# A change to a kernel

A Trainium2 kernel in raw Bass. Each change is traced through the code before it is run; then its result is given, and at the end why.

## The inputs

From the reference program:

~~~python
D_MODEL = 1024
BATCH = 1
SEQ = 256
DEPTH = 2
GRID_W = 64
CTX_LEN = 256
N_EVEN = (DEPTH + 1) // 2
N_ODD = DEPTH // 2
C_HYENA = D_MODEL // 2
C_NA = D_MODEL - C_HYENA
NA_HEAD_DIM = 32
NA_HEADS = C_NA // NA_HEAD_DIM
NA_WIN_R = 8
NA_WIN_C = 16
NA_QB = 16
NA_BAND = NA_QB + NA_WIN_C
HYENA_ORDER = 2
HYENA_SHORT = 3
HYENA_EMB = 33
HYENA_BANDS = (HYENA_EMB - 1) // 2
HYENA_FILTER_HID = 64
HYENA_FAST_DECAY = 0.3
HYENA_SLOW_DECAY = 1.5
HYENA_TARGET = 1e-2
F_GROUPS = 4
D_FF = 2816
N_EXPERTS = 8
TOP_K = 2
D_FF_EXPERT = 3584
N_MOD = 6
EPS = 1e-6
NEG_INF = -1e30
N_MIXERS = 2
N_RET = (DEPTH + 1) // 2
N_S5 = DEPTH // 2
RET_HEADS = 4
RET_DK = D_MODEL // RET_HEADS
RET_DV = 2 * RET_DK
RET_QK = RET_HEADS * RET_DK
RET_V = RET_HEADS * RET_DV
RET_PROJ = 2 * RET_QK + 2 * RET_V
RET_CHUNK = 128
ROPE_BASE = 10000.0
S5_GROUP = 16
S5_GROUPS = D_MODEL // S5_GROUP
S5_STATE = 64
DT_MIN = 1e-3
DT_MAX = 1e-1
CONV_W = 3
_drawn_inputs = setup_inputs
def setup_inputs(seed=0):
    out = dict(first_inputs(seed))
    for name, value in second_inputs(seed + 1).items():
        if name != "x":
            out[name + "_2"] = value
    return out
def setup_inputs(seed=0):
    import zlib
    import numpy as np
    out = dict(_drawn_inputs(seed))
    spreads = {}
    factors = {'hy_f_b1': 2.96,
     'hy_f_b2': 3.605,
     'na_rpb': 4.767,
     's5_lam_re_2': 64.0,
     's5_log_dt_2': 120.672,
     's5_b_re_2': 192.016,
     's5_b_im_2': 23.382,
     's5_c_re_2': 172.856,
     's5_c_im_2': 25.269,
     'ffn_conv_b_2': 5.171,
     'final_norm_g_2': 22.693,
     'hy_f_freq': 3.258,
     's5_lam_im_2': 5.511,
     'hy_short_b': 2.702,
     'b_router': 2.708}
    for name, (base, spread) in spreads.items():
        noise = np.random.default_rng([zlib.crc32(name.encode()), seed]).standard_normal(out[name].shape)
        drawn = base * np.exp(spread * noise) if base else spread * noise
        out[name] = __import__('jax').numpy.asarray(drawn.astype(out[name].dtype))
    for name, factor in factors.items():
        out[name] = (out[name] * factor).astype(out[name].dtype)
    return out
~~~

## The kernel

This version passes the check below. Parts that the changes do not touch are left out, as marked.

~~~python
import math
from contextlib import ExitStack
import numpy as np
import concourse.bass as bass
from concourse import mybir
F32 = mybir.dt.float32
F32R = mybir.dt.float32r
I32 = mybir.dt.int32
U32 = mybir.dt.uint32
ACT = mybir.ActivationFunctionType
ALU = mybir.AluOpType
AX = mybir.AxisListType
P = 128
D = 1024
KD = D // P
SEQ = 256
TT = SEQ // P
# ... lines 18 to 21 left out
CH = 512
# ... lines 23 to 26 left out
GRID_W = 64
GRID_R = SEQ // GRID_W
WIN_R, WIN_C = 8, 16
RPB_R, RPB_C = 2 * WIN_R - 1, 2 * WIN_C - 1
HEADS = 16
HEAD_DIM = 32
# ... lines 33 to 53 left out
    def step(self, ins, sem=None):
        sem = sem or self.own
        self.n[sem.name] = self.n.get(sem.name, 0) + 1
        ins.then_inc(sem, 1)
        return sem, self.n[sem.name]
    def link(self, ins, sem=None):
# ... lines 60 to 70 left out
        self.earlier, self.done_earlier = earlier, done_earlier
        self.first = {}
        for i, it in enumerate(items):
# ... lines 74 to 97 left out
def build(nc, A, out):
    with ExitStack() as ctx:
# ... lines 100 to 102 left out
        def sem(name):
            if name not in sems:
                sems[name] = ctx.enter_context(nc.semaphore(name))
            return sems[name]
# ... lines 107 to 158 left out
        ident = sb("ident", [P, P])
# ... lines 160 to 166 left out
        PS = [ctx.enter_context(nc.psum_tensor(f"bank{i}", [P, BANK], F32)) for i in range(8)]
# ... lines 168 to 180 left out
        def bank(i, a=None):
            return PS[i][:, :] if a is None else PS[i][:, :].rearrange("p (a b) -> p a b", a=a)
        def over(ap, n):
            return ap.unsqueeze(1).to_broadcast([ap.shape[0], n, ap.shape[1]])
        def along(ap, n):
            return ap.unsqueeze(2).to_broadcast([ap.shape[0], ap.shape[1], n])
        short_w = vec[:, 24:60].rearrange("p (t m) -> p t m", t=3)
        short_b = vec[:, 60:72]
        skip = vec[:, 72:80]
        lam_re, lam_im, log_dt, s5_d = vec[:, 80:112], vec[:, 112:144], vec[:, 144:176], vec[:, 176:184]
        conv_w = [vec[:, 184 + 66 * l:250 + 66 * l].rearrange("p (t m) -> p t m", t=3) for l in range(2)]
        conv_b = [vec[:, 316 + 22 * l:338 + 22 * l] for l in range(2)]
        ss, std, rinv = small[:, 126:130], small[:, 2:4], small[:, 4:6]
        csil = small[:, 6:30]
        sk_rn = small[:, 30:38]
        rsum, rsum_inv = small[:, 38:70], small[:, 70:102]
        mx = small[:, 102:104]
        bn6 = small[:, 104:116].rearrange("p (t s) -> p t s", t=2)
        bn2 = small[:, 116:120].rearrange("p (t s) -> p t s", t=2)
        gstd, grstd = small[:, 120:122], small[:, 122:124]
        std_ctx, rinv_ctx = small[:, 130:132], small[:, 132:134]
        pick_row = small[:, 134:136]
        def ada_part(i):
            return AD[:, D * i:D * (i + 1)]
        ZC = at(0, HY_CHUNKS, SEQ)
        ACX = at(0, D)
        GX = at(2 * D, D)
        QT = at(3072, 4, SEQ)
        KT = at(4096, 4, SEQ)
        KCT = at(5120, 4, SEQ)
        V = at(6144, TT, CH)
        VC = at(7168, TT, CH)
        FW3 = at(3072, 4 * CH, parts=HY_HID)
        FEATS = at(5120, SEQ, parts=HY_EMB)
        FW1 = at(5376, HY_HID, parts=HY_EMB)
        FW2 = at(5440, HY_HID, parts=HY_HID)
        FV = at(5504, 4, parts=HY_HID)
        FA = [at(5632 + 256 * i, SEQ, parts=HY_HID) for i in range(5)]
        YT = at(8192, KD, SEQ)
        CX = at(8192, TT, D)
        HCT = at(8192, KD, SEQ)
        KS = at(10240, 2, 4, CH)
        ABS = AD[:, 2 * D:6 * D].rearrange("p (o t d n) -> p o t d n", o=2, t=TT, d=2)
        DFTF = at(14336, TT, 2 * SEQ)
        IDFT = at(15360, 4, SEQ)
        FH = at(16384, TT, 4, CH)
        DFTB = at(20480, TT, 2 * SEQ)
        DEC = at(21504, TT, CH)
        BIA = [at(off, 4, GRID_R, GRID_W) for off in (16384, 17408, 18432, 19456, 13312, 14336, 15360, 20480)]
        WIN = at(21568, GRID_W)
        NS = [at(10240 + 512 * i, 512) for i in range(2)]
        NP = [at(11264 + 512 * i, 512) for i in range(2)]
# ... lines 233 to 238 stand in the diff
        HYT = [at(20544 + 512 * i, CH) for i in range(2)]
        XT_MIX = at(18496, BANK)
        NFT = at(21632, CH)
        eps = small[:, 124:125]
        HID = at(0, FF_CHUNKS, SEQ)
        SIL = [at(5632 + 512 * i, 2, SEQ) for i in range(2)]
        XT = at(6656, BANK)
        GC = [at(7168 + 512 * i, 2, SEQ) for i in range(2)]
        SPREADS = [(0, 0), "ctx", (0, 1), (0, 2), (1, 0), (1, 1), (1, 2), (2, 0), (2, 1), (2, 2), (3, 0), (3, 1), (3, 2)]
        BY_ACT = ((2, 0), (3, 1), (3, 2))
        def spread_at(which):
            return SPREADS.index(which) + 1
        def mod_evacs(which):
            n = spread_at(which)
            alone = sum(w in BY_ACT for w in SPREADS[:n])
            return 2 * n + 2 * alone, 2 * (n - alone)
        def mod_row(a, g):
            return MODR[:, g, :] if a < 3 else G[:, BANK * (g % 2):BANK * (g % 2) + BANK]
        FOD = at(8192, TT, 2 * SEQ)
        FOL = at(9216, 2, TT, SEQ)
        FAB = at(10240, TT, 4, 2 * SEQ)
        FYT = at(14336, KD, SEQ)
        def bcast(row):
            return row.partition_broadcast(P)
        NORM = {n: i for i, n in enumerate(["hy", "ctx", "ffn", "four", "moe", "fin0", "ret", "cf0", "s5", "cf1", "fin1"])}
        TURN = {n: i for i, n in enumerate(["hy", "ctx", "ffn", "four", "moe", "ret", "cf0", "s5", "cf1"])}
        GB_LOADS = {n: i for i, n in enumerate(["hy", "ctx", "ffn", "four", "moe", "fin0", "fin1"])}
        RET_TILES = 2 * RET_HEADS
        HID_FFN, HID_CF = 0, [FF // 256, 2 * (FF // 256)]
        GAIN_USES = {"ffn": 2, "four": 3, "moe": 4, "fin0": 5, "fin1": 9}
        def parts(name, at_byte, off, *shape):
            return nc.alloc_sbuf_tensor_at(name, [P, *shape], F32R, offset=at_byte + 4 * off)
        E8 = EXPERTS
        NARROW, WIDE, EXTRA = 64, P, 32
        FULL = WIDE + EXTRA
        MAX_ROUNDS = E8 + SEQ * 2 // (FULL + 1)
        COLS = MAX_ROUNDS + 1
        NEXT = 2 * COLS
        CAND = 2 * E8
        SPLIT = 4
        HALF = TILE // 2
        WH = [parts(f"w_high{i}", arena_at, HALF * i, HALF) for i in range(SPLIT)]
        WL = [parts(f"w_low{i}", arena_at, HALF * (SPLIT + i), HALF) for i in range(SPLIT)]
        MHTH = [parts(f"hidden_high{i}", arena_at, 8192 + 512 * i, 4, P) for i in range(2)]
        MHTL = [parts(f"hidden_low{i}", arena_at, 9216 + 512 * i, 4, P) for i in range(2)]
        MHTN = [at(10240 + 256 * i, 2, P) for i in range(2)]
        MHTX = [at(10752 + P * i, P) for i in range(2)]
        XGF = at(11008, KD, NARROW)
        XGX = at(11520, KD, EXTRA)
        XGH = parts("tokens_high", ad_at, 0, KD, P)
        XGL = parts("tokens_low", ad_at, D, KD, P)
# ... lines 290 to 386 left out
        def moe_tensor(pe, mod_rows):
# ... lines 388 to 398 left out
            pe.wait_ge(sem("modr_ready"), 7)
            pe.matmul(PS[4][:, 0:1], ident[:, :], ones[:, 0:1], start=True, stop=True).then_inc(sem("w_used"), USED_FREE)
            pe.matmul(PS[4][:, 1:2], ident[:, :], ones[:, 0:1], start=True, stop=True).then_inc(sem("tile_used"), RING)
# ... lines 402 to 407 left out
            def turn_gates():
                for i, pg in enumerate((PGW, PGN)):
                    for t in range(TT):
                        mm = pe.transpose(PS[3][:, SEQ * i + P * t:SEQ * i + P * t + P], pg[:, t, :], ident[:, :])
# ... lines 412 to 415 left out
            pe.wait_ge(sem("modr_ready"), 8)
# ... lines 417 to 419 left out
            def narrow(g):
                pe.wait_ge(sem("xg_low"), g + 1)
                for c in range(MOE_STEPS):
# ... lines 423 to 438 left out
                    if 1 <= c <= MOE_CHUNKS:
# ... lines 440 to 444 left out
                        for b in range(2):
                            o = SEQ * ((c - 1) % 2) + P * b
                            mm = pe.transpose(PS[7][:, o:o + P], MS[(c - 1) % 2][:, P * b:P * b + P], ident[:, :])
# ... lines 448 to 479 left out
            def wide(g, j):
# ... lines 481 to 519 left out
                for t in range(TT):
                    mm = pe.transpose(PS[3][:, SEQ + P * t:SEQ + P * t + P], PGX[:, t, :], ident[:, :])
                mm.then_inc(sem("extra_gathered"), 1)
                pe.wait_ge(sem("extra_x"), j + 1)
                for c in range(MOE_STEPS):
# ... lines 525 to 532 left out
                    if 1 <= c <= MOE_CHUNKS:
# ... lines 534 to 538 left out
                        pe.transpose(PS[3][:, P:2 * P], MSX[(c - 1) % 2], ident[:, :])
                        for q in range(4):
                            mm = pe.transpose(PS[7][:, P * q:P * q + P], MS[(c - 1) % 2][:, P * q:P * q + P], ident[:, :])
# ... lines 542 to 571 left out
            pe.matmul(PS[2][:, 0:1], ident[:, :], ones[:, 0:1], start=True, stop=True).then_inc(sem("moe_done"), 1)
            pe.wait_ge(sem("moe_added"), 1)
        def moe_scalar(act, ch):
# ... lines 575 to 577 left out
            def tokens_high():
                for i in range(2):
                    act.activation(XGF[:, 4 * i:4 * i + 4, :], bank(i, 4)[:, :, 0:NARROW], ACT.Copy)
                for i in range(2):
                    ins = act.activation(XGH[:, 4 * i:4 * i + 4, :], bank(i, 4), ACT.Copy)
# ... lines 583 to 595 left out
            def narrow(g):
                now, after = experts_of(g)
                i = 0
                for c in range(MOE_STEPS):
# ... lines 600 to 611 left out
                    if 1 <= c <= MOE_CHUNKS:
# ... lines 613 to 616 left out
                        act.activation(MHTN[(c - 1) % 2], PS[7][:, o:o + SEQ].rearrange("p (b n) -> p b n", b=2), ACT.Copy)\
# ... lines 618 to 621 left out
            def wide(g, j):
                now, after = experts_of(g)
                def split(kind, c, first=0, last=4):
                    for q in range(first, last):
# ... lines 626 to 631 left out
                        act.activation(WH[half % SPLIT][:, :], slot(moe_first + i)[:, HALF * (half % 2):HALF * (half % 2) + HALF], ACT.Copy)\
# ... lines 633 to 642 left out
                def hidden_high(c):
                    if 1 <= c <= MOE_CHUNKS:
# ... lines 645 to 648 left out
                        act.activation(MHTX[(c - 1) % 2], PS[3][:, P:2 * P], ACT.Copy)
                        act.activation(MHTH[(c - 1) % 2][:, :, :], bank(7, 4), ACT.Copy).then_inc(sem("hid_high"), 1)
                act.wait_ge(sem("extra_gathered"), 2 * j + 1)
                act.activation(XGX, PS[1][:, 0:SEQ].rearrange("p (k n) -> p k n", k=KD), ACT.Copy).then_inc(sem("extra_x"), 1)
# ... lines 653 to 674 left out
            act.activation(GT1[:, 0, :], M8[:, 0, :], ACT.Copy).then_inc(sem("ring_free"), 1)
# ... lines 676 to 885 left out
        def s5_step(i):
            t, pair = divmod(i, S5_PAIRS)
            return t, pair // 2, pair % 2, 2 * pair
# ... lines 889 to 933 left out
        def ret_turn_evac(act, ch, h):
            for t in range(TT):
                act.wait_ge(sem("ret_turned"), 2 * h + t + 1)
                ch.step(act.activation(OTT[:, 4 * h:4 * h + 4, P * t:P * t + P], bank(4 + t, 4), ACT.Copy), sem("ott_ready"))
# ... lines 938 to 947 left out
        def s5_vector(dve, ch, tt, ts, stt, to_period, gain_of, scale_shift, turn_evac, mod_ready, mod_here):
            link = ch.link
            mag, ar, ai, nr, den, fr, fi, t0, t1 = (SP[:, i, :] for i in range(3, 12))
            gain_of("s5", "scale", ada_part(1))
# ... lines 952 to 985 left out
            stt(CFI, CTMP[0], -1.0, CFI, ALU.mult, ALU.subtract, sem("s5_c"))
            tt(CFR, CFR, CTMP[1], ALU.subtract, sem("s5_c"))
            ts(NCFR, CFR, -1.0, None, ALU.mult, s=sem("s5_c"))
            def skip_term(g):
# ... lines 990 to 993 left out
                stt(SU, UT[:, q, P * t:P * t + P], s5_d[:, q:q + 1], PS[2 + g % 2][:, 0:P], ALU.mult, ALU.add, sem("s5_du"))
# ... lines 995 to 1034 left out
            gain_of("cf1", "scale", ada_part(4))
# ... lines 1036 to 1072 left out
        def _(pool):
# ... lines 1074 to 1077 left out
            pool.dma_start(ident[:, :], A["t_ident"]).then_inc(sem("ident_landed"), 16)
# ... lines 1079 to 1092 left out
            def bias_load(gi):
                t, h0 = gi // 4, 4 * (gi % 4)
                for rr in range(2):
                    for h in range(4):
                        off = ((h0 + h) * RPB_R + WIN_R - 1 - (2 * t + rr)) * RPB_C + WIN_C - GRID_W
                        src = bass.AP(A["na_rpb"].tensor, off, [[1, GRID_W], [RPB_C, GRID_R], [1, GRID_W]])
# ... lines 1099 to 1127 left out
        def _(pe):
            def turn(name, b=0):
                i = TURN[name]
                for t in range(TT):
                    pe.wait_ge(sem("norm_h"), 2 * i + t + 1)
                    for half in range(2):
                        for q in range(4):
                            k = 4 * half + q
                            mm = pe.transpose(PS[b + 2 * t + half][:, P * q:P * q + P], H[:, t, P * k:P * k + P], ident[:, :])
# ... lines 1137 to 1149 left out
            def mod_spread(a, g, which, b=0):
                pe.wait_ge(sem("modr_ready"), 3 * a + g + 1)
# ... lines 1152 to 1282 left out
            pe.wait_ge(sem("abs_sum"), 2)
            pe.wait_ge(sem("pool_filled"), 3)
            turned("ctx")
            for o in range(2):
                for c in range(4):
                    mm = pe.matmul(PS[6][:, 4 * o + c:4 * o + c + 1], ABS[:, o, 0, 0, P * c:P * c + P], ones[:, 0:1], start=True, stop=True)
            mm.then_inc(sem("filter_out"), 1)
            base = sa.first["q_in"]
            for j in range(2):
                sa.need(pe, base + j)
                columns(sa, base + j, 4 + j, HT).then_inc(sa.done, 1)
            base = sa.first["k_in"]
            for j in range(2):
                if j:
                    pe.wait_ge(sem("zc_ready"), 6)
                else:
                    pe.wait_ge(sem("filter_ready"), 12)
                sa.need(pe, base + j)
                columns(sa, base + j, 6 if j == 0 else 0, HT)
                columns(sa, base + j, 7 if j == 0 else 1, HCT).then_inc(sa.done, 1)
            base = sa.first["v_in"]
            pe.wait_ge(sem("qkv_ready"), 2)
            for h in range(2):
                sa.need(pe, base + h)
                w = cols_of(base + h, 4)
                for s in range(4):
                    src = HT if s < 2 else HCT
                    for k in range(4):
                        mm = pe.matmul(bank(2 + s), src[:, 4 * h + k, P * (s % 2):P * (s % 2) + P], w[:, k, :],
                                       start=h + k == 0, stop=h == 1 and k == 3)
                mm.then_inc(sa.done, 1)
            pe.wait_ge(sem("idft_landed"), 16)
            for o in range(2):
                if o == 0:
                    pe.wait_ge(sem("zc_ready"), 6)
                    pe.wait_ge(sem("qkv_ready"), 10)
                else:
                    pe.wait_ge(sem("hy_out"), 4)
                for t in range(TT):
                    for c in range(4):
                        mm = pe.transpose(PS[t][:, P * c:P * c + P], ZC[:, c, P * t:P * t + P], ident[:, :])
                    mm.then_inc(sem("hy_turned"), 1)
                pe.wait_ge(sem("hy_vt"), 2 * (o + 1))
                for i in range(4):
                    for t in range(TT):
                        mm = pe.matmul(bank(2 + i), DFTF[:, t, P * i:P * i + P], VT[:, t, :], start=t == 0, stop=t == 1)
                mm.then_inc(sem("hy_spec"), 1)
                mod_rows(sa, 0, 1 + o, 0, KD, 1)
                pe.wait_ge(sem("hy_prod"), o + 1)
                for c in range(4):
                    for i in range(4):
                        mm = pe.matmul(PS[6 + c // 2][:, SEQ * (c % 2):SEQ * (c % 2) + SEQ], YF[:, i, P * c:P * c + P], IDFT[:, i, :],
# ... lines 1335 to 1348 stand in the diff
                for kc in range(4):
                    v = V if kc < 2 else VC
                    mm = pe.matmul(PS[4 + t][32 * (h % 4):32 * (h % 4) + 32, P * (h // 4):P * (h // 4) + P],
                                   v[:, kc % 2, 32 * h:32 * h + 32], NPT[it % 2][:, kc, :], start=kc == 0, stop=kc == 3)
                mm.then_inc(sem("na_out"), 1)
# ... lines 1354 to 1366 stand in the diff
                for kc in range(4):
                    mm = pe.transpose(PS[2 + it % 2][:, P * kc:P * kc + P], NP[it % 2][:, P * kc:P * kc + P], ident[:, :])
# ... lines 1369 to 1376 stand in the diff
            pe.wait_ge(sem("yt_na"), 2)
            def second_spread(j):
                if j == 2:
                    mod_taken((0, 1))
                    mod_spread(0, 2, 0)
            def rows_behind(st, a, g, addition):
                pe.wait_ge(sem("x_part"), 3 * addition + 1)
                mod_rows(st, a, g, 0, KD, 4)
            rows_out(sa, "mix", lambda k: YT[:, k, :], 4, second_spread)
            rows_behind(sa, 1, 0, 0)
            mod_taken((0, 2))
            turn("ffn")
            turned("ffn")
            gated_ffn(sa, "ffn_up", "ffn_down", HID_FFN, lambda: mod_spread(1, 0, 0, 4))
            rows_behind(sa, 1, 1, 1)
            turn("four")
            turned("four")
            pe.wait_ge(sem("four_landed"), 32)
            for t in range(TT):
                for g in range(4):
                    b = 4 * t + g
                    if b == 4:
                        pe.wait_ge(sem("modr_ready"), 5)
                    for k in range(2):
                        mm = pe.matmul(bank(b), HT[:, 2 * g + k, P * t:P * t + P], FOD[:, k, :], start=k == 0, stop=k == 1)
                    mm.then_inc(sem("four_feat"), 1)
            pe.wait_ge(sem("four_ab_act"), 3)
            mod_rows(sa, 1, 2, 0, KD, 4)
            pe.wait_ge(sem("four_ab_act"), 4)
            pe.wait_ge(sem("four_ab_dve"), 4)
            for f in range(KD):
                if f == 2:
                    pe.wait_ge(sem("modr_ready"), 6)
                    mod_spread(1, 1, 0, 4)
                if f == 6:
                    mod_taken((1, 1))
                    mod_spread(1, 2, 0, 4)
                g, half = f // 2, f % 2
                for s in range(4):
                    t, im = s % 2, s // 2
                    mm = pe.matmul(PS[f // 2][:, SEQ * half:SEQ * half + SEQ],
                                   FAB[:, t, g, SEQ * im + P * half:SEQ * im + P * half + P], FOL[:, im, t, :],
                                   start=s == 0, stop=s == 3)
                if half:
                    mm.then_inc(sem("four_feat"), 1)
            mod_taken((1, 2))
            rows_out(sa, "four", lambda k: FYT[:, k, :], 4, lambda j: pe.wait_ge(sem("four_ab_act"), j + 5))
            rows_behind(sa, 2, 0, 2)
            turn("moe")
            turned("moe")
            moe_tensor(pe, mod_rows)
            mod_spread(2, 0, 1)
            mod_taken((2, 0))
            turn("ret")
            turned("ret")
# ... lines 1432 to 1471 left out
            def ret_turn(h):
                pe.wait_ge(sem("ret_gated"), 2 * (h + 1))
                for t in range(TT):
                    if h >= 1:
                        pe.wait_ge(sem("ott_ready"), 2 * (h - 1) + t + 1)
                    elif t == 1:
                        pe.wait_ge(sem("modr_ready"), 9)
                    for q in range(4):
                        mm = pe.transpose(PS[4 + t][:, P * q:P * q + P], SG[:, t, h, P * q:P * q + P], ident[:, :])
# ... lines 1481 to 1581 left out
        def _(act):
            ch = Chain(act, sem("act_chain"))
            def input_stats(x, landed, scratch, deviation):
                act.wait_ge(sem(landed), 16)
                for t in range(TT):
                    ch.link(act.activation(scratch[:, t, :], x[:, t, :], ACT.Square, accum_out=ss[:, t:t + 1]))
                    ch.step(act.activation(deviation[:, t:t + 1], ss[:, t:t + 1], ACT.Sqrt, scale=1.0 / D, bias=eps), sem("norm_std"))
            def mod_evac(which, first, b=0):
                act.wait_ge(sem("mod_spread"), spread_at(which))
                for j in range(4 if which in BY_ACT else 2):
                    ch.step(act.activation(first[:, BANK * j:BANK * (j + 1)], bank(b + j), ACT.Copy), sem("mod_act"))
            def norm_stats(x, count=None, addition=None):
                ch.step(act.activation(ss[:, 2:3], eps, ACT.Sqrt))
                for t in range(TT):
# ... lines 1596 to 1600 left out
                    ch.step(act.activation(std[:, t:t + 1], ss[:, t:t + 1], ACT.Sqrt, scale=1.0 / D, bias=eps), sem("norm_std"))
            def turn_evac(name, dst, b=0):
                i = TURN[name]
                for t in range(TT):
                    act.wait_ge(sem("norm_turned"), 4 * i + 2 * t + 1)
                    ch.step(act.activation(dst[:, 0:4, P * t:P * t + P], bank(b + 2 * t, 4), ACT.Copy), sem("ht_act"))
            def tokens_high(part):
                for side in ("ht_act", "ht_dve"):
                    act.wait_ge(sem(side), 2 * (TURN[TURN_OF[part]] + 1))
                for h in range(2):
                    act.activation(HT_HIGH[part][:, 4 * h:4 * h + 4, :], HT[:, 4 * h:4 * h + 4, :], ACT.Copy).then_inc(sem("ht_high"), 1)
            def weights_high(st, part, halves, room):
                base = st.first[part]
                for n, tile, q in halves:
# ... lines 1615 to 1618 left out
                    act.activation(high_of(part, n), slot(base + tile)[:, HALF * q:HALF * q + HALF], ACT.Copy).then_inc(sem("up_high"), 1)
            def gated_ffn(st, up, hid_base, conv=None, spread=None):
                def hidden_high(j):
                    act.wait_ge(sem("hid_taken"), hid_base + j + 1)
                    act.activation(HID_HIGH[:, 2 * j:2 * j + 2, :], SIL[j % 2], ACT.Copy).then_inc(sem("hid_top"), 1)
                base = st.first[up]
                for j in range(FF // 256):
# ... lines 1626 to 1645 left out
                    else:
                        for m in range(2):
                            ch.step(act.activation(GC[j % 2][:, m, :], PS[b][:, SEQ * m:SEQ * m + SEQ], ACT.Identity,
                                                   scale=conv_w[conv][:, 2, 2 * j + m:2 * j + m + 1],
# ... lines 1650 to 1659 left out
            rows = A["b_ada"][0:1, :].rearrange("o (g j n) -> o g j n", g=ADA_GROUPS, j=4)
            for j in range(4):
                for r in range(2):
                    act.dma_start(MODR[32 * j + r:32 * j + r + 1, :, :], rows[:, :, j, :]).then_inc(sem("bias_landed"), 16)
            act.wait_ge(sem("front_ready"), 1)
            act.wait_ge(sem("vec_landed"), 16)
            ch.step(act.activation(csil, vec[:, 0:24], ACT.Silu), sem("c_silu"))
            for l in range(2):
                act.wait_ge(sem("filter_ready"), l + 1)
                ch.step(act.activation(FA[3 + l], FA[2], ACT.Sin), sem("filter_sin"))
            input_stats(X, "x_landed", H, std)
            act.wait_ge(sem("filter_ready"), 11)
            for o in range(2):
                fo = FH.rearrange("p t o n -> p t (o n)")[:, :, 2 * CH * o:2 * CH * (o + 1)]
                ch.step(act.activation(ABS[:, o].rearrange("p t d n -> p t (d n)"), fo, ACT.Abs), sem("filter_sin"))
            for i in range(4):
                act.wait_ge(sem("ks_done"), i + 1)
                ch.step(act.activation(KS[:, 0, i, :], bank(4 + i), ACT.Copy), sem("ks_ready"))
            input_stats(CX, "ctx_landed", HT[:, :, :].rearrange("p a b -> p (a b)").rearrange("p (t d) -> p t d", t=TT), std_ctx)
            mod_evac((0, 0), ada_part(0))
            mod_evac("ctx", ACX)
            turn_evac("hy", HT)
            for i in range(4, 8):
                act.wait_ge(sem("ks_done"), i + 1)
                ch.step(act.activation(KS[:, 1, i % 4, :], bank(i), ACT.Copy), sem("ks_ready"))
            turn_evac("ctx", HCT, 4)
            base = sa.first["hy_in"]
            for j in range(6):
                sa.wait_done(act, base + j)
                if j == 0:
                    act.wait_ge(sem("norm_h"), 4)
                for m in range(2):
                    c = 2 * j + m
                    ch.step(act.activation(ZC[:, c, :], PS[j % 4][:, SEQ * m:SEQ * m + SEQ], ACT.Identity,
                                           scale=short_w[:, 1, c:c + 1], bias=short_b[:, c:c + 1]), sem("zc_tap"))
            base = sa.first["q_in"]
            for j in range(2):
                sa.wait_done(act, base + j)
                for m in range(2):
                    src = PS[4 + j][:, SEQ * m:SEQ * m + SEQ].rearrange("p (r c) -> p r c", c=GRID_W)
                    dst = QT[:, 2 * j + m, :].rearrange("p (r c) -> p r c", c=GRID_W)[:, :, ::-1]
                    ins = act.activation(dst, src, ACT.Copy)
                ch.step(ins, sem("qkv_ready"))
            base = sa.first["k_in"]
            for j in range(2):
                sa.wait_done(act, base + j)
                for s, dst in enumerate((KT, KCT)):
                    ch.step(act.activation(dst[:, 2 * j:2 * j + 2, :], bank((6 if j == 0 else 0) + s, 2), ACT.Copy), sem("qkv_ready"))
            sa.wait_done(act, sa.first["v_in"] + 1)
            for s in range(4):
                ch.step(act.activation((V if s < 2 else VC)[:, s % 2, :], bank(2 + s), ACT.Copy), sem("qkv_ready"))
            for o in range(2):
# ... lines 1712 to 1739 stand in the diff
            turn_evac("ffn", HT)
            gated_ffn(sa, "ffn_up", HID_FFN, spread=(1, 0))
            norm_stats(X, 2, 1)
            turn_evac("four", HT)
            for i in range(0, 8, 2):
                act.wait_ge(sem("four_feat"), i + 1)
                ch.step(act.activation(FAB[:, i // 4, i % 4, :], bank(i), ACT.Copy), sem("four_ab_act"))
            for f in range(4):
                if f in (1, 3):
                    mod_evac((1, 1 + f // 2), ada_part(2 + 2 * (f // 2)), 4)
                act.wait_ge(sem("four_feat"), f + 9)
                ch.step(act.activation(FYT[:, 2 * f:2 * f + 2, :], bank(f, 2), ACT.Copy), sem("four_ab_act"))
            norm_stats(X, 3, 2)
            turn_evac("moe", HT)
            moe_scalar(act, ch)
            act.wait_ge(sem("moe_added"), 1)
            norm_stats(X)
            mod_evac((2, 0), AD[:, 0:2 * D])
            norm_stats(X, 4)
            turn_evac("ret", HT)
            tokens_high("ret_qk")
            weights_high(sbm, "ret_qk", ret_halves(2, 4), 4)
            act.wait_ge(sem("ret_arg"), 1)
            ch.step(act.activation(RSIN, RANG[2], ACT.Sin), sem("ret_table"))
            act.wait_ge(sem("ret_arg"), 2)
            ch.step(act.activation(RCOS, RANG[3], ACT.Sin), sem("ret_table"))
            weights_high(sbm, "ret_qk", ret_halves(4, 5), 4)
            mod_evac((2, 1), ada_part(2), 4)
            weights_high(sbm, "ret_qk", ret_halves(5, RET_TILES + 1), 4)
            base = sbm.first["ret_vg"]
            for n in range(8):
                weights_high(sbm, "ret_qk", ret_halves(RET_TILES + 2 * n + 1, min(RET_TILES + 2 * n + 3, RET_TILES + 16)), 4)
                sbm.wait_done(act, base + 2 * n + 1)
                for t in range(TT):
                    dst = (RV if n < 4 else SG)[:, t, n % 4, :]
                    ch.step(act.activation(dst, bank(2 + 2 * (n % 2) + t), ACT.Copy if n < 4 else ACT.Silu), sem("vg_ready"))
            for h in range(RET_HEADS):
                act.wait_ge(sem("ret_var"), h + 1)
                ch.step(act.activation(gstd, bn2[:, :, 1], ACT.Sqrt, bias=eps), sem("ret_std"))
                if h >= 1:
                    ret_turn_evac(act, ch, h - 1)
            ret_turn_evac(act, ch, RET_HEADS - 1)
            mod_evac((2, 2), ada_part(4))
            norm_stats(X, 5, 3)
            turn_evac("cf0", HT)
            gated_ffn(sbm, "cf_up0", HID_CF[0], 0, (3, 0))
            ch.step(act.activation(SP[:, 0, :], log_dt, ACT.Exp), sem("s5_dt"))
            act.wait_ge(sem("s5_arg"), 1)
            ch.step(act.activation(SP[:, 3, :], SP[:, 2, :], ACT.Exp), sem("s5_trig"))
            ch.step(act.activation(EK[:, 1], EA[:, 2], ACT.Sin), sem("s5_trig"))
            ch.step(act.activation(EK[:, 0], EA[:, 3], ACT.Sin), sem("s5_trig"))
# ... lines 1791 to 1793 left out
            for j in range(4):
                sbm.wait_done(act, base + j)
                ch.step(act.activation(UT[:, 2 * j:2 * j + 2, :], bank(4 + j, 2), ACT.Copy), sem("s5_u"))
# ... lines 1797 to 1817 left out
        def _(dve):
# ... lines 1819 to 1827 left out
            def stt(out, a, sc, b, op0, op1, s=None):
                link(dve.scalar_tensor_tensor(out=out, in0=a, scalar=sc, in1=b, op0=op0, op1=op1), s)
            def to_period(dst, x, tmp, quarter, s):
# ... lines 1831 to 1833 left out
                stt(dst, tmp, -PI_A, x, ALU.mult, ALU.add)
                stt(dst, tmp, -PI_B, dst, ALU.mult, ALU.add)
                stt(dst, tmp, -PI_C, dst, ALU.mult, ALU.add)
# ... lines 1837 to 1839 left out
            def gain_of(name, gain, scale):
                if gain == "load":
                    dve.wait_ge(sem("gain_landed"), 16 * (GB_LOADS[name] + 1))
                    stt(G[:, :], scale, 1.0, G[:, :], ALU.add, ALU.mult)
                else:
                    ts(G[:, :], scale, 1.0, None, ALU.add)
# ... lines 1846 to 1848 left out
            def scale_shift(name, x, shift, gain=G[:, :], dev=std, inv=rinv):
                for t in range(TT):
# ... lines 1851 to 1853 left out
                    stt(H[:, t, :], x[:, t, :], inv[:, t:t + 1], gain, ALU.mult, ALU.mult, sem("gain_used") if t == TT - 1 else None)
# ... lines 1855 to 1860 left out
            def mod_ready(st, a, g, b):
                st.wait_done(dve, st.first[f"ada{a}_{g}"] + KD - 1)
                dve.wait_ge(*((sem("mod_bias"), (192, 384, 448 if g == 0 else 576)[a - 1]) if a else (sem("bias_landed"), 128)))
                tt(mod_row(a, g), mod_row(a, g), bank(b), ALU.add, sem("modr_ready"))
# ... lines 1865 to 1870 left out
            def mod_gain(g, gain):
                dve.wait_ge(sem("mod_spread"), g + 1)
                for j in range(2):
                    c = slice(BANK * j, BANK * (j + 1))
                    stt(gain[:, c], bank(2 + j), 1.0, gain[:, c], ALU.add, ALU.mult, sem("mod_dve"))
# ... lines 1876 to 1898 left out
            def gated_ffn(st, up, hid_base, conv=None, spread=None):
# ... lines 1900 to 1905 left out
                for j in range(FF // 256):
# ... lines 1907 to 1920 left out
                    if conv is not None:
                        k = (FF // 256) * conv + j
                        dve.wait_ge(sem("conv_tap"), 2 * k + 2)
                        for m in range(2):
                            c = 2 * j + m
                            g, o = GC[j % 2][:, m, :], SEQ * m
                            stt(g[:, 2:SEQ], PS[b][:, o:o + SEQ - 2], conv_w[conv][:, 0, c:c + 1], g[:, 2:SEQ], ALU.mult, ALU.add)
                            stt(g[:, 1:SEQ], PS[b][:, o:o + SEQ - 1], conv_w[conv][:, 1, c:c + 1], g[:, 1:SEQ], ALU.mult, ALU.add,
# ... lines 1929 to 1944 left out
            def pick_rows(i, r):
                link(dve.tensor_reduce(pick_row[:, i:i + 1], ident[:, :].rearrange("p (q r) -> p r q", r=32)[:, r, :], AX.X, ALU.add))
# ... lines 1947 to 1973 left out
            scale_shift("ctx", CX, ACX, GX, std_ctx, rinv_ctx)
            turn_evac("ctx", HCT, 4)
            pick_rows(1, 2)
            base = sa.first["hy_in"]
            for j in range(6):
                dve.wait_ge(sem("zc_tap"), 2 * j + 2)
                for m in range(2):
                    c, o = 2 * j + m, SEQ * m
                    stt(ZC[:, c, 1:SEQ], PS[j % 4][:, o:o + SEQ - 1], short_w[:, 0, c:c + 1], ZC[:, c, 1:SEQ], ALU.mult, ALU.add)
                    stt(ZC[:, c, 0:SEQ - 1], PS[j % 4][:, o + 1:o + SEQ], short_w[:, 2, c:c + 1], ZC[:, c, 0:SEQ - 1], ALU.mult, ALU.add,
                        sem("zc_ready") if m else None)
            dve.wait_ge(sem("filter_out"), 11)
            ts(sk_rn, PS[6][:, 0:8], EPS, None, ALU.add, s=sem("filter_ready"))
            link(dve.reciprocal(sk_rn, sk_rn))
            T4 = HYT
            for o in range(2):
                dve.wait_ge(sem("hy_spec"), o + 1)
                if o:
                    dve.wait_ge(sem("hy_conv"), 4)
                for f in range(2):
                    ur, ui, kr, ki = bank(2 + f), bank(4 + f), KS[:, o, f, :], KS[:, o, 2 + f, :]
                    tt(YF[:, f, :], ur, kr, ALU.mult)
                    tt(T4[0], ui, ki, ALU.mult)
                    tt(YF[:, 2 + f, :], ur, ki, ALU.mult)
                    tt(T4[1], ui, kr, ALU.mult)
                    tt(YF[:, f, :], YF[:, f, :], T4[0], ALU.subtract)
                    tt(YF[:, 2 + f, :], YF[:, 2 + f, :], T4[1], ALU.add)
                tt(YF[0:1, 0, :], PS[2][0:1, :], KS[0:1, o, 0, :], ALU.mult)
                tt(YF[0:1, 2, :], PS[4][0:1, :], KS[0:1, o, 2, :], ALU.mult, sem("hy_prod"))
                mod_ready(sa, 0, 1 + o, 1)
                for c in range(4):
                    dve.wait_ge(sem("hy_conv"), 4 * o + 2 * (c // 2) + 2)
                    y = PS[6 + c // 2][:, SEQ * (c % 2):SEQ * (c % 2) + SEQ]
                    tmp = T4[c % 2][:, 0:SEQ]
                    ts(tmp, y, sk_rn[:, 4 * o + c:4 * o + c + 1], None, ALU.mult)
                    stt(tmp, ZC[:, c, :], skip[:, 4 * o + c:4 * o + c + 1], tmp, ALU.mult, ALU.add)
                    tt((YT if o else ZC)[:, c, :], ZC[:, 4 * (o + 1) + c, :], tmp, ALU.mult, sem("hy_out"))
            def row_factors(t):
                dve.wait_ge(sem("na_exp"), HEADS * (t + 1))
                link(dve.reciprocal(rsum_inv[:, HEADS * t:HEADS * t + HEADS], rsum[:, HEADS * t:HEADS * t + HEADS]))
                if t:
                    dve.wait_ge(sem("na_o_turned"), t)
                link(dve.tensor_copy(NFT.rearrange("p (h d) -> p h d", d=HEAD_DIM),
                                     along(rsum_inv[:, HEADS * t:HEADS * t + HEADS], HEAD_DIM)), sem("na_norm"))
            def head_outputs(t):
                dve.wait_ge(sem("na_out"), HEADS * (t + 1))
                dve.wait_ge(sem("na_factor"), t + 1)
                tt(YT[:, 4:8, P * t:P * t + P], bank(4 + t, 4), NF[:, t], ALU.mult, sem("yt_na"))
            for it in range(TT * HEADS):
                gi = it // 4
                dve.wait_ge(sem("na_scores"), it + 1)
# ... lines 2025 to 2039 stand in the diff
            mod_here((0, 2))
            gain_of("ffn", "load", ada_part(4))
            add_to_x(0, sa, sa.first["mix"] + 3, ada_part(2), XT_MIX)
            scale_shift("ffn", X, ada_part(3))
            turn_evac("ffn", HT)
            gated_ffn(sa, "ffn_up", HID_FFN, spread=(1, 0))
            mod_here((1, 0))
            add_to_x(1, sa, sa.first["ffn_down"] + FF // 256 - 1, ada_part(5), XT)
            gain_of("four", "load", ada_part(1))
            scale_shift("four", X, ada_part(0))
            turn_evac("four", HT)
            mod_ready(sa, 1, 1, 4)
            for i in range(1, 8, 2):
                dve.wait_ge(sem("four_feat"), i + 1)
                link(dve.tensor_copy(FAB[:, i // 4, i % 4, :], bank(i)), sem("four_ab_dve"))
            mod_ready(sa, 1, 2, 4)
            mod_evac((1, 1), ada_part(3), 4)
            mod_evac((1, 2), ada_part(5), 4)
            mod_here((1, 2))
            gain_of("moe", "load", ada_part(4))
            add_to_x(2, sa, sa.first["four"] + 3, ada_part(2), XT)
            scale_shift("moe", X, ada_part(3))
            turn_evac("moe", HT)
            mod_ready(sa, 2, 0, 4)
            moe_vector(dve, ch, mod_ready)
            dve.wait_ge(sem("gain_landed"), 16 * (GB_LOADS["fin0"] + 1))
            for t in range(TT):
                inverse_rms("fin0", t)
                stt(X[:, t, :], X[:, t, :], rinv[:, t:t + 1], G[:, :], ALU.mult, ALU.mult, sem("x_ready") if t else None)
            mod_here((2, 0))
            gain_of("ret", "scale", ada_part(1))
            scale_shift("ret", X, ada_part(0))
            turn_evac("ret", HT)
            dve.wait_ge(sem("ret_landed"), 48)
            link(dve.tensor_copy(RANG[0], RPOS))
            ts(RANG[0], RANG[0], INVF, None, ALU.mult)
            to_period(RANG[2], RANG[0], RANG[1], 0, sem("ret_arg"))
            to_period(RANG[3], RANG[0], RANG[1], 1, sem("ret_arg"))
            tokens_low("ret_qk")
            weights_low(sbm, "ret_qk", ret_halves(2, 4))
            dve.wait_ge(sem("ret_table"), 2)
            base = sbm.first["ret_qk"]
            for j in range(RET_TILES):
                dst = (QR if j < 4 else KR)[:, 2 * (j % 4):2 * (j % 4) + 2, :]
                if j == 3:
                    mod_evac((2, 1), ada_part(3), 4)
                sbm.wait_done(dve, base + j)
                tt(RM[0], bank(j % 2, 2), over(RCOS, 2), ALU.mult)
                tt(RM[1], bank(j % 2, 2), over(RSIN, 2), ALU.mult, sem("rot_done"))
                tt(dst[:, 0, :], RM[0][:, 0, :], RM[1][:, 1, :], ALU.subtract)
                tt(dst[:, 1, :], RM[1][:, 0, :], RM[0][:, 1, :], ALU.add, sem("rot_out"))
# ... lines 2091 to 2116 left out
            gain_of("cf0", "scale", ada_part(4))
# ... lines 2118 to 2124 left out
            s5_vector(dve, ch, tt, ts, stt, to_period, gain_of, scale_shift, turn_evac, mod_ready, mod_here)
# ... lines 2126 to 2130 left out
            for t in range(TT):
                inverse_rms("fin1", t)
                stt(H[:, t, :], X[:, t, :], rinv[:, t:t + 1], G[:, :], ALU.mult, ALU.mult, sem("out_ready") if t else None)
def shape_tables():
# ... lines 2135 to 2159 left out
    start = np.clip(q - WIN_C // 2, 0, GRID_W - WIN_C)[:, None]
    key = np.arange(GRID_W)[None, :]
# ... lines 2162 to 2225 left out
~~~

## The check

Each version is built for the chip and then run in the instruction-level simulator with its race detector on. The run must end, and the outputs must be finite and agree with the reference within bounds. A version can fail by a data race, a semaphore race, a deadlock, NaN or inf, wrong values, a read of memory that it has not written, or a refusal by the build. The simulator fills memory that was never written with NaN and refuses most reads of bytes that still belong to an earlier tile. The race detector takes semaphore waits and drains, with what follows from them, as order. Queue order serves between TensorE's matmuls and transposes, except in the row-tile case below; on another engine it does not order a compute instruction's write after an earlier compute instruction's read, whatever the distance. It also counts as data races, when nothing orders them, two engines on one PSUM bank and 32-partition quadrant, reads included; two matmuls from different row tiles of one tiling mode into one bank and quadrant; and two Pool instructions in which different Q7 cores both read or both write the same 16 partitions, the cores being counted from each operand's start partition. A wait on an engine's compute instruction covers its earlier compute instructions. Most reads of SBUF or PSUM bytes last written under another tensor's name are refused, padding included.

## Change 1, to the kernel above

~~~diff
--- before.py
+++ after.py
@@ -233,6 +233,8 @@
         NPT = [at(12288 + 512 * i, 4, P) for i in range(2)]
         VT = H[:, 0, :].rearrange("p (t n) -> p t n", t=TT)
         NF = H[:, 1, :].rearrange("p (t k n) -> p t k n", t=TT, k=4)
+        def score_bank(it):
+            return PS[(0, 1, 6, 7)[it % 4]]
         def backwards(ap):
             return ap.rearrange("p k (r c) -> p (k r) c", c=GRID_W)[:, :, ::-1]
         YF = HT[:, :, :].rearrange("p a b -> p (a b)").rearrange("p (i n) -> p i n", i=4)
@@ -1335,14 +1337,17 @@
                                        start=i == 0, stop=i == 3)
                     mm.then_inc(sem("hy_conv"), 1)
             NA = TT * HEADS
-            def scores(it):
-                t, h = it // HEADS, it % HEADS
-                r, c = 32 * (h % 4), h // 4
-                if it >= 2:
-                    pe.wait_ge(sem("na_max"), it - 1)
-                pe.matmul(PS[it % 2][:, 0:SEQ], QT[r:r + 32, c, P * t:P * t + P], KT[r:r + 32, c, :], start=True, stop=True)
-                pe.matmul(PS[it % 2][:, SEQ:2 * SEQ], QT[r:r + 32, c, P * t:P * t + P], KCT[r:r + 32, c, :], start=True, stop=True)\
-                    .then_inc(sem("na_scores"), 1)
+            def scores(pair):
+                heads = (2 * pair, 2 * pair + 1)
+                if pair >= 2:
+                    pe.wait_ge(sem("na_max"), 2 * pair - 2)
+                for o, keys in ((0, KT), (SEQ, KCT)):
+                    for it in heads:
+                        t, h = it // HEADS, it % HEADS
+                        r, c = 32 * (h % 4), h // 4
+                        mm = pe.matmul(score_bank(it)[:, o:o + SEQ], QT[r:r + 32, c, P * t:P * t + P], keys[r:r + 32, c, :], start=True, stop=True)
+                        if o:
+                            mm.then_inc(sem("na_scores"), 1)
             def weigh(it):
                 t, h = it // HEADS, it % HEADS
                 pe.wait_ge(sem("na_pt"), it + 1)
@@ -1354,13 +1359,13 @@
             def row_factors(t):
                 pe.wait_ge(sem("na_norm"), t + 1)
                 for k in range(4):
-                    mm = pe.matmul(PS[6 + t][:, P * k:P * k + P], NFT[:, P * k:P * k + P], ident[:, :], start=True, stop=True)
+                    mm = pe.matmul(PS[t][:, P * k:P * k + P], NFT[:, P * k:P * k + P], ident[:, :], start=True, stop=True)
                 mm.then_inc(sem("na_o_turned"), 1)
             scores(0)
             pe.wait_ge(sem("hy_out"), 8)
             for it in range(NA):
-                if it + 1 < NA:
-                    scores(it + 1)
+                if it % 2 == 0 and it + 2 < NA:
+                    scores(it // 2 + 1)
                 pe.wait_ge(sem("na_exp"), it + 1)
                 if it >= 2:
                     pe.wait_ge(sem("na_pt"), it - 1)
@@ -1369,8 +1374,8 @@
                 mm.then_inc(sem("na_turned"), 1)
                 if it >= 1:
                     weigh(it - 1)
-                if it in (HEADS + 2, NA - 1):
-                    row_factors(it // (NA - 1))
+                if it >= NA - 2:
+                    row_factors(it - NA + 2)
             weigh(NA - 1)
             mod_spread(0, 1, 0)
             pe.wait_ge(sem("na_factor"), 2)
@@ -1712,28 +1717,24 @@
                 for t in range(TT):
                     act.wait_ge(sem("hy_turned"), 2 * o + t + 1)
                     ch.step(act.activation(VT[:, t, :], bank(t), ACT.Copy), sem("hy_vt"))
-            def context_scores(it):
-                act.wait_ge(sem("na_scores"), it + 1)
-                if it >= 2:
-                    act.wait_ge(sem("na_exp"), it - 1)
-                ch.step(act.activation(NS[it % 2][:, SEQ:2 * SEQ], PS[it % 2][:, SEQ:2 * SEQ], ACT.Copy, scale=HEAD_DIM ** -0.5), sem("na_ctx"))
-            context_scores(0)
-            for it in range(TT * HEADS):
+            def probabilities(it):
                 act.wait_ge(sem("na_max"), it + 1)
                 if it >= 2:
                     act.wait_ge(sem("na_turned"), it - 1)
                 ch.step(act.activation(NP[it % 2], NS[it % 2], ACT.Exp, bias=mx[:, it % 2:it % 2 + 1],
                                        accum_out=rsum[:, it:it + 1]), sem("na_exp"))
+            probabilities(0)
+            for it in range(TT * HEADS):
                 if it + 1 < TT * HEADS:
-                    context_scores(it + 1)
+                    probabilities(it + 1)
                 act.wait_ge(sem("na_turned"), it + 1)
                 if it >= 2:
                     act.wait_ge(sem("na_out"), it - 1)
                 ch.step(act.activation(backwards(NPT[it % 2]), PS[2 + it % 2][:, :].rearrange("p (r c) -> p r c", c=GRID_W), ACT.Copy), sem("na_pt"))
-                if it in (HEADS + 2, TT * HEADS - 1):
-                    t = it // (TT * HEADS - 1)
+                if it >= TT * HEADS - 2:
+                    t = it - (TT * HEADS - 2)
                     act.wait_ge(sem("na_o_turned"), t + 1)
-                    ch.step(act.activation(backwards(NF[:, t]), PS[6 + t][:, :].rearrange("p (r c) -> p r c", c=GRID_W), ACT.Copy), sem("na_factor"))
+                    ch.step(act.activation(backwards(NF[:, t]), PS[t][:, :].rearrange("p (r c) -> p r c", c=GRID_W), ACT.Copy), sem("na_factor"))
             mod_evac((0, 1), ada_part(2))
             mod_evac((0, 2), ada_part(4))
             norm_stats(X, 1, 0)
@@ -2025,15 +2026,14 @@
                 dve.wait_ge(sem("rpb_ready"), gi + 1)
                 if it >= 2:
                     dve.wait_ge(sem("na_exp"), it - 1)
-                dve.wait_ge(sem("na_ctx"), it + 1)
-                stt(NS[it % 2][:, 0:SEQ], PS[it % 2][:, 0:SEQ], HEAD_DIM ** -0.5,
+                dve.tensor_scalar(NS[it % 2][:, SEQ:2 * SEQ], score_bank(it)[:, SEQ:2 * SEQ], HEAD_DIM ** -0.5, None, ALU.mult)
+                stt(NS[it % 2][:, 0:SEQ], score_bank(it)[:, 0:SEQ], HEAD_DIM ** -0.5,
                     BIA[gi][:, it % 4].rearrange("p r k -> p (r k)"), ALU.mult, ALU.add)
                 link(dve.tensor_reduce(mx[:, it % 2:it % 2 + 1], NS[it % 2], AX.X, ALU.max, negate=True), sem("na_max"))
                 if it == HEADS + 1:
                     row_factors(0)
-                if it == HEADS + 4:
-                    head_outputs(0)
             row_factors(1)
+            head_outputs(0)
             head_outputs(1)
             mod_evac((0, 1), ada_part(3))
             mod_evac((0, 2), ada_part(5))
~~~

### Trace

1. The hunks in order.
 - Helper: adds `score_bank(it)`, giving banks 0, 1, 6, 7 by `it % 4`.
 - Tensor `scores`: takes a pair of heads, writes two banks, and waits on `na_max` only from pair 2.
 - Tensor `row_factors`: moves from `PS[6 + t]` to `PS[t]`.
 - Head loop: `scores(0)` still stands before `pe.wait_ge(sem("hy_out"), 8)`; later pairs go out at even `it`. `row_factors` runs at `it` 30 and 31.
 - Scalar: `context_scores` and `na_ctx` go; `probabilities` runs one head ahead; NF is evacuated from `PS[t]` at 30 and 31.
 - Vector: an added `tensor_scalar` scales the context half, the `na_ctx` wait goes, and `head_outputs(0)` moves to the end.

2. Row tiles inside `scores`. Heads 0 and 1 have r = 0 and 32, hence different row tiles, and write banks 0 and 1. Heads 2 and 3 have r = 64 and 96, in banks 6 and 7. Head 4 returns to bank 0 with r = 0, the same row tile as head 0. So no two row tiles share a score bank within this loop. The skill's PSUM page makes different row tiles in one bank the hazard, and `score_bank` keeps them apart.

3. Bank reuse by pairs. Pair 2 (heads 4, 5) waits `na_max >= 2`, meaning heads 0 and 1 were reduced, and Vector's reads of banks 0 and 1 come before those reductions. Middle: pair 8 (heads 16, 17) waits for 14, so heads 12 and 13 are done. Last: pair 15 (heads 30, 31) waits for 28, so heads 28 and 29's predecessors 26 and 27 in banks 6 and 7 are done. The formula `2 * pair - 2` matches the reuse distance.

4. Who owns banks 0 and 1 before `scores(0)`? In the hyena loop, for o = 1, the transposes write `PS[t]` and Scalar evacuates them into VT. Tensor waits `hy_vt >= 4`, so those reads are over. Next comes `mod_rows(sa, 0, 1 + o, 0, KD, 1)`, with bank 1 as its last argument. Its consumer on Vector is `mod_ready(sa, 0, 1 + o, 1)`, whose printed body is `tt(mod_row(a, g), mod_row(a, g), bank(b), ALU.add, sem("modr_ready"))`. With b = 1 this reads all of bank 1.

5. Does anything order that read before the new write? Vector for o = 1 issues the YF products, increments `hy_prod` to 2, and only then runs `mod_ready`. Tensor waits `hy_prod >= 2`, runs sixteen convolution matmuls into banks 6 and 7, and enters `scores(0)`. For pair 0, `if pair >= 2` is false, so there is no wait. Its second matmul is head 1, `score_bank(1)` = `PS[1]`, columns 0 to 255; the fourth writes columns 256 to 511 of the same bank.
 The `hy_prod` increment precedes the bank 1 read, so it cannot cover it. The wait that would cover it is `hy_out >= 8`, because o = 1's `hy_out` increments follow `mod_ready` on Vector, but it stands after `scores(0)`. No wait on `modr_ready` lies between.
 In the old code `scores(0)` touched only bank 0, and head 1 in bank 1 was issued after the `hy_out` wait. The pairing pulled head 1 ahead of it.

6. Could the order follow another way? For o = 0, the `hy_out >= 4` wait in the o = 1 pass covers the earlier `mod_ready`. For o = 1 there is no such later wait before the scores. `mod_ready` additionally waits on the `ada0_2` tiles and the bias, which only delays it. So Tensor's write and Vector's read of bank 1, all four quadrants, are unordered. The written values could also replace the modulation row before it is added.

7. Banks 6 and 7 in `scores(1)`. They held convolution results, read by Vector before `hy_out` reaches 8. `scores(1)` is issued in the loop after that wait, which closes it.

8. `row_factors` in banks 0 and 1. At `it` = 30 Tensor has waited `na_exp >= 31`; `probabilities(30)` waited `na_max >= 31`, so head 28's reads of bank 0 are over. At `it` = 31, `na_norm >= 2` follows `na_exp >= 32`, so head 29's bank 1 is free. The row tiles of earlier score matmuls in these banks are separated by those waits.

9. What follows in banks 0 and 1? After `weigh(NA - 1)` comes `mod_spread(0, 1, 0)`, and only then `pe.wait_ge(sem("na_factor"), 2)`. `weigh(31)` waits `na_pt >= 32`, which covers Scalar's NF copy for t = 0, issued at trip 30. The t = 1 copy reads `PS[1]` after the step to `na_pt` 32, so it is not covered.
 `mod_spread`'s body is partly left out; its visible wait is `modr_ready`. Scalar's `mod_evac((0, 1), ada_part(2))` reads `bank(b + j)` for j = 0, 1, so the spread fills banks 0 and 1. On the printed lines this is a second unordered pair on bank 1, with the unseen lines leaving some doubt.

10. Deadlock at the tail. Scalar's trip 30 waits `na_o_turned >= 1`; Tensor's trip 30 supplies it after `na_exp >= 31`, `na_pt >= 29` and `weigh(29)`, needing `na_pt` 30. Vector supplied `na_norm` 1 at trip 17. Vector's `row_factors(1)` needs `na_exp` 32, already issued by `probabilities(31)` before Scalar's trip 30 copy. Trip 31 then needs `na_norm` 2, which follows. The chain ends. In `probabilities(it + 1)`, `na_turned >= it` is supplied by Tensor's previous trip.

11. Vector additions. `tensor_scalar` takes one PSUM input and writes fp32 SBUF, which is legal; the `stt` has one PSUM and one SBUF input. The unlinked `tensor_scalar` precedes the `stt`, and the wait behind the `stt`, a later instruction, covers it ahead of the reduction, though `link`'s body is left out. NS reuse is guarded by `na_exp >= it - 1`. With Scalar no longer reading the score bank, dropping `na_ctx` removes no needed order. `head_outputs(0)` at the end still waits `na_out` and `na_factor`, and bank 4 is not rewritten earlier in the loop.

12. Weighing. Step 5 is met first, rests wholly on printed waits, and holds on every schedule as an unordered pair; step 9 is a likely second of the same kind. Wrong values might follow, but the detector should speak first. The forecast is a data race on PSUM bank 1 between `scores(0)` head 1 and Vector's `mod_ready(sa, 0, 2, 1)`.

Verdict before the run: it fails with a data race (chance of passing: 4 in 100).

### Result

The version failed with a data race.

~~~text
PsumBankConflict: PSUM bank conflict (core 0): PE WRITE(bank1) and the earlier DVE READ(bank1) both use PSUM bank 1, partitions 0-31, and nothing orders them: the earlier instruction is DVE instruction #128 and engine PE is only synchronized with DVE instructions through #127.
Prior Instruction I-12811 : DVE TensorTensor wait:S[bias_landed]>=128 out=[dt.float32@MODR_set+1024:[[1536, 128], [1, 512]]] in=[dt.float32@MODR_set+1024:[[1536, 128], [1, 512]], dt.float32@bank1_set:[[512, 128], [1, 512]]] op=AluOpType.add  update:S[modr_ready]++1
Current Instruction I-1512 :  PE Matmult out=[dt.float32@bank1_set:[[512, 128], [1, 256]]] in=[dt.float32@arena_set+724992:[[22528, 32], [1, 256]], dt.float32@arena_set+723968:[[22528, 32], [1, 128]]] start_tensor_calc=True stop_tensor_calc=True tile_size=(32, 128) tile_position=(32, 0) 
~~~

## Trying a fix

Step 5 found it: the message's DVE instruction #128, ending in `modr_ready`, is `mod_ready(sa, 0, 2, 1)`; PE's I-1512 at tile_position (32, 0) is head 1. `scores(0)` must follow `hy_out` 8. Step 9's likely bank 1 race needs `na_factor` 2 before `mod_spread(0, 1, 0)`.

~~~diff
--- before.py
+++ after.py
@@ -1362,6 +1362,6 @@
                     mm = pe.matmul(PS[t][:, P * k:P * k + P], NFT[:, P * k:P * k + P], ident[:, :], start=True, stop=True)
                 mm.then_inc(sem("na_o_turned"), 1)
+            pe.wait_ge(sem("hy_out"), 8)
             scores(0)
-            pe.wait_ge(sem("hy_out"), 8)
             for it in range(NA):
                 if it % 2 == 0 and it + 2 < NA:
@@ -1378,6 +1378,6 @@
                     row_factors(it - NA + 2)
             weigh(NA - 1)
+            pe.wait_ge(sem("na_factor"), 2)
             mod_spread(0, 1, 0)
-            pe.wait_ge(sem("na_factor"), 2)
             pe.wait_ge(sem("yt_na"), 2)
             def second_spread(j):
~~~

Vector's o = 1 `hy_out` steps follow `mod_ready`, so count 8 covers the bank 1 read before head 1 writes. Count 2 of `na_factor` covers both NF copies before the spread. Neither wait forms a cycle: `hy_out` needs no scores, and Scalar's trip 31 needs only `row_factors(1)`, issued earlier. No count or space changes. The remaining risk is a hidden fault in left-out lines, such as the Pool's waits or the body of `link`. Chance of passing: 85 in 100.

The patched version passed the check.

The run confirms that the race is gone in the simulator; the patched version was not run on a chip. It fixes the fault but over-orders: "must follow `hy_out` 8" is too strong, since by the printed lines `modr_ready` 3 suffices. Pair 0 loses its overlap with the hyena outputs. The `na_factor` move rests on left-out lines and was not tested alone. "needs only `row_factors(1)`" omits `na_turned` 32 and `na_out` 30, also issued earlier.

## Why change 1 failed

By the stated check, two engines on one PSUM bank and quadrant need an order, reads included. Before the change, `scores(0)` wrote only bank 0, and head 1 went out behind `hy_out`. A run on a chip could go wrong too if the accesses meet in time: the Trainium skill's PSUM page says that a TensorE write during a VectorE read there raises `PSUM_COLLISION` and mostly spoils the read (not run).

The trace in hindsight. The forecast was right, and step 5 decided it.

Step 3 is false in "heads 28 and 29's predecessors 26 and 27": heads 26 and 27 precede heads 30 and 31 in banks 6 and 7. The conclusion holds, since a wait for 28 covers heads 0 to 27.

Step 9's second pair rested partly on left-out lines of `mod_spread`. The failing run stopped earlier, and the patched version put `pe.wait_ge(sem("na_factor"), 2)` ahead of `mod_spread(0, 1, 0)` in the same patch, so no run shows that pair alone. It stays likely, not confirmed. Step 11 rested on the unseen body of `link`.

To carry over. When work is regrouped so that a prologue call touches more PSUM banks than before, find the last access of every other engine to each newly touched bank, read or write, and check that a wait covering it stands ahead of the first new write to that bank.
